# A change to a kernel

A Trainium2 kernel in raw Bass. Each change is traced through the code before it is run; then its result is given, and at the end why.

## The inputs

From the reference program:

~~~python
D_MODEL = 1024
BATCH = 1
SEQ = 128
DEPTH = 2
DEC_BATCH = 1
DEC_SEQ = 512
PAST_LEN = 128
GRID_W = 64
N_HEADS = 16
N_KV_HEADS = 4
HEAD_DIM = D_MODEL // N_HEADS
Q_W = N_HEADS * HEAD_DIM
KV_W = N_KV_HEADS * HEAD_DIM
AXIS_DIM = HEAD_DIM // 2
ROPE_THETA = 10000.0
Q_BLOCK = 128
D_CONV = D_MODEL // 2
CONV_K = 31
N_EXPERTS = 16
N_GROUPS = 4
EXPERTS_PER_GROUP = N_EXPERTS // N_GROUPS
TOP_K = 2
D_EXPERT = D_MODEL // 4
IN_W = Q_W + 2 * KV_W + 2 * D_CONV + 2 * D_MODEL
EPS = 1e-6
kernel_name = "hybrid_prefix_diffusion_gqa_conformer_moe_step"
_drawn_inputs = setup_inputs
def setup_inputs(seed: int = 0) -> dict:
    key = jax.random.key(seed)
    ks = jax.random.split(key, 32)
    f32 = jnp.float32
    def nrm(k, shape, scale):
        return jax.random.normal(k, shape, f32) * scale
    D = D_MODEL
    return {
        'x_prompt': nrm(ks[0], (BATCH, SEQ, D), 1.0),
        'x_sample': nrm(ks[1], (DEC_BATCH, DEC_SEQ, D), 1.0),
        'cache_k': nrm(ks[2], (DEC_BATCH, DEPTH, PAST_LEN, N_KV_HEADS, HEAD_DIM), 1.0),
        'cache_v': nrm(ks[3], (DEC_BATCH, DEPTH, PAST_LEN, N_KV_HEADS, HEAD_DIM), 1.0),
        'c': nrm(ks[4], (DEC_BATCH, D), 1.0),
        'c_ctx': nrm(ks[5], (D,), 1.0),
        'norm1_g': 1.0 + nrm(ks[6], (DEPTH, D), 0.02),
        'w_ada': nrm(ks[7], (DEPTH, D, 6 * D), 0.5 * D ** -0.5),
        'b_ada': nrm(ks[8], (DEPTH, 6 * D), 0.02),
        'w_in': nrm(ks[9], (DEPTH, D, IN_W), D ** -0.5),
        'q_norm_g': 1.0 + nrm(ks[10], (DEPTH, HEAD_DIM), 0.02),
        'k_norm_g': 1.0 + nrm(ks[11], (DEPTH, HEAD_DIM), 0.02),
        'w_attn_o': nrm(ks[12], (DEPTH, Q_W, D), Q_W ** -0.5),
        'conv_w': nrm(ks[13], (DEPTH, CONV_K, D_CONV), CONV_K ** -0.5),
        'conv_b': nrm(ks[14], (DEPTH, D_CONV), 0.02),
        'conv_ln_g': 1.0 + nrm(ks[15], (DEPTH, D_CONV), 0.02),
        'conv_ln_b': nrm(ks[16], (DEPTH, D_CONV), 0.02),
        'w_conv_o': nrm(ks[17], (DEPTH, D_CONV, D), D_CONV ** -0.5),
        'w_out': nrm(ks[18], (DEPTH, D, D), D ** -0.5),
        'norm2_g': 1.0 + nrm(ks[19], (DEPTH, D), 0.02),
        'w_router': nrm(ks[20], (D, N_EXPERTS), D ** -0.5),
        'router_bias': nrm(ks[21], (N_EXPERTS,), 0.01),
        'w_gate': nrm(ks[22], (DEPTH, N_EXPERTS, D, D_EXPERT), D ** -0.5),
        'w_up': nrm(ks[23], (DEPTH, N_EXPERTS, D, D_EXPERT), D ** -0.5),
        'w_down': nrm(ks[24], (DEPTH, N_EXPERTS, D_EXPERT, D), D_EXPERT ** -0.5),
        'final_norm_g': 1.0 + nrm(ks[25], (D,), 0.02),
    }
def setup_inputs(seed=0):
    import zlib
    import numpy as np
    out = dict(_drawn_inputs(seed))
    spreads = {}
    factors = {'cache_k': 3.371,
     'cache_v': 2.797,
     'q_norm_g': 3.439,
     'conv_ln_g': 3.364,
     'conv_ln_b': 6.157,
     'final_norm_g': 2.795}
    for name, (base, spread) in spreads.items():
        noise = np.random.default_rng([zlib.crc32(name.encode()), seed]).standard_normal(out[name].shape)
        drawn = base * np.exp(spread * noise) if base else spread * noise
        out[name] = __import__('jax').numpy.asarray(drawn.astype(out[name].dtype))
    for name, factor in factors.items():
        out[name] = (out[name] * factor).astype(out[name].dtype)
    return out
~~~

## The kernel

This version passes the check below. Parts that the changes do not touch are left out, as marked.

~~~python
from contextlib import ExitStack
import numpy as np
import concourse.bass as bass
from concourse import mybir
F32, F32R = mybir.dt.float32, mybir.dt.float32r
U32, I32 = mybir.dt.uint32, mybir.dt.int32
ALU, ACT, AX = mybir.AluOpType, mybir.ActivationFunctionType, mybir.AxisListType
P = 128
D = 1024
DEPTH = 2
KC = D // P
LT, NT = 4, 5
# ... lines 13 to 21 left out
UNIT = 2048
CW = PAD + NLAT + PAD + PAD + P + PAD
CO = CW - 2 * PAD
CTX0 = NLAT + 2 * PAD
MAXT = (2 * NTOK) // P + NE + 1
SKIP = 1 << 20
# ... lines 28 to 43 stand in the diff
        self.section = "before"
        self.count = {"before": {}, "layer": {}, "after": {}}
        self.events = {}
        self.alias = {}
        self.banks = {}
    def raised(self, sem, event, by):
        n = self.count[self.section].get(sem, 0) + by
        self.count[self.section][sem] = n
        if event is not None:
            assert event not in self.events or self.section == "before", event
            self.events[event] = (sem, self.section, n)
    def order_drains(self):
# ... lines 56 to 64 stand in the diff
        before = self.known.count["before"].get(sem, 0)
        per = self.known.count["layer"].get(sem, 0)
        if section == "before":
            return sem, n
        if section == "after":
            return sem, before + DEPTH * per + n
        if l is None:
            return sem, before + (DEPTH - 1) * per + n
        n += before - (per if previous else 0)
        assert n > 0, event
        return sem, l * per + n
class Counts:
    def __init__(self, ledger, sems):
        self.led, self.sems, self.l, self.steps = ledger, sems, None, 0
    def at(self, *event, previous=False):
        if self.led.known is None:
            return self.sems("uncounted"), 1
        sem, value = self.led.value(event, self.l, previous)
        return self.sems(sem), value
    def up(self, sem, *event, by=1):
        self.led.raised(sem, event or None, by)
        return self.sems(sem), by
    def step(self):
        self.steps += 1
        return self.up("v_step", "v", self.steps)
    def bank(self, name):
        return self.led.banks.get(name, 0) if self.led.known is None else self.led.known.banks[name]
    def filled(self, name):
        return self.up(f"psum_full{self.bank(name)}", "filled", name)
    def drained(self, name):
        return self.up(f"psum_drained{self.bank(name)}", "drained", name)
# ... lines 96 to 99 left out
def _build(nc, io, out, ledger, ctx):
    semd = {}
    def sems(name):
        if name not in semd:
            semd[name] = ctx.enter_context(nc.semaphore(name))
        return semd[name]
    base = (nc.sbuf_base + 63) // 64 * 64
    KB = 1024
    R_RAW = base
    R_W = R_RAW + 16 * KB
    R_Q = R_W + 32 * KB
    R_U = R_Q + 20 * KB
    R_A = R_U + 40 * KB
# ... lines 113 to 115 left out
    def at(name, shape, dt, offset):
        return nc.alloc_sbuf_tensor_at(name, shape, dt, offset=offset)
    def const(name, shape, dt=F32):
        n = int(np.prod(shape[1:])) * 4
        t = at(name, shape, dt, top[0])
        top[0] += (n + 31) // 32 * 32
        assert top[0] <= nc.sbuf_usable_end, name
        return t
    raw = at("raw", [P, 2, UNIT], F32, R_RAW)
    raw_x = [at(f"raw_x{i}", [P, UNIT], F32, R_A + (68 + 8 * i) * KB) for i in range(2)]
    w_hi = at("w_hi", [P, 2, UNIT], F32R, R_W)
    w_lo = at("w_lo", [P, 2, UNIT], F32R, R_W + 16 * KB)
# ... lines 128 to 192 left out
        return t
# ... lines 194 to 200 stand in the diff
    rq = at("rq", [P, 2, LT, DH], F32, R_A + 69 * KB)
# ... lines 202 to 204 left out
    mcol = const("mcol", [P, 2, 2, KC])
    n1col = const("n1col", [P, KC])
# ... lines 207 to 217 left out
    cmax = const("cmax", [P, GQ])
# ... lines 219 to 226 stand in the diff
    rb = const("rb", [P, NE])
# ... lines 228 to 249 left out
    rows = routed("rows", [P, 2, NT, 4], U32)
# ... lines 251 to 253 left out
    wrow = routed("wrow", [P, 1], F32)
# ... lines 255 to 261 stand in the diff
    mod_d = dram("mod_d", (2, 6 * D))
    h_d = dram("h_d", (NTOK, D))
    ha_d = dram("ha_d", (NTOK, D))
# ... lines 265 to 271 left out
        def take(self, name, bank=None):
# ... lines 273 to 276 left out
    fills = Banks()
    MM3 = ((0, 0), (0, 1), (1, 0))
# ... lines 279 to 292 stand in the diff
    @block.tensor
    def _(eng):
        T = Counts(ledger, sems)
        last = {}
        def fill(name, bank=None):
            b = fills.take(name, bank)
            if b in last:
# ... lines 300 to 334 stand in the diff
                    b = fill(("uT", c, part))
                    for i, t in enumerate(tiles):
                        ins = nc.tensor.transpose(ps[:, b, i * P:(i + 1) * P], xn[:, t, c * P:(c + 1) * P], ident[:, :])
# ... lines 338 to 340 left out
            for nu in range(3):
                bs = [fill(("qkv", nu, t)) for t in range(NT)]
                for kh in range(2):
                    n = U_QKV + 2 * nu + kh
                    eng.wait_ge(*T.at("w_lo", n))
# ... lines 346 to 439 left out
            for h in range(NH):
# ... lines 441 to 443 left out
                p_transposes(h, 0)
# ... lines 445 to 465 stand in the diff
                ctx_scores(h + 1)
# ... lines 467 to 475 stand in the diff
                    b = fill(("cvT", t))
                    c0 = t * P if t < LT else CTX0
# ... lines 478 to 480 left out
            for b8 in range(KC):
                if b8 == KC - 1:
                    conv_tokens()
                eng.wait_ge(*T.at("w_lo", gate_units(b8)[0]))
# ... lines 485 to 506 left out
            for nh in range(2):
                bs = [fill(("wo", nh, t)) for t in range(NT)]
                for kh in range(2):
                    n = U_OUT + 2 * nh + kh
                    eng.wait_ge(*T.at("w_lo", n))
                    s = (n) % 2
                    for t in range(NT):
                        for c in range(4):
                            k = kh * 4 + c
                            for w, x in MM3:
                                ins = mm(ps[:, bs[t], :], (m_hi, m_lo)[x][:, k, t * P:(t + 1) * P],
                                         (w_hi, w_lo)[w][:, s, c * 512:(c + 1) * 512],
                                         start=(k == 0 and w + x == 0), stop=(k == 7 and w == 1))
                        if kh == 1:
# ... lines 521 to 528 stand in the diff
                    b = fill(("u2T", t, i), (2 * t + i) % 6)
# ... lines 530 to 534 left out
            for t in range(NT + 1):
                if t < NT:
                    u2_transposes(t)
                if t >= 1:
# ... lines 539 to 543 left out
                    for k in range(KC):
                        ins = mm(ps[:, rbank, (t - 1) * NE:t * NE], u2_t[:, (t - 1) % 2, k, :], wr[:, k, :],
                                 start=(k == 0), stop=(k == KC - 1))
                    if t == NT:
# ... lines 548 to 560 stand in the diff
            eng.sem_inc(sems("passed_T"), 1)
            g0 = eng.value_load(start_i[0:1, NE + 1:NE + 2], min_val=1, max_val=DEPTH * MAXT)
# ... lines 563 to 569 left out
            for e in range(NE):
                eng.wait_ge(*T.at("w_lo", U_MOE + 3 * e + 1))
                eng.sem_inc(sems("passed_T"), 1)
# ... lines 573 to 575 left out
                with eng.Fori(lo, hi) as j:
# ... lines 577 to 590 left out
                    eng.wait_ge(*T.at("w_lo", U_MOE + 3 * e + 2))
# ... lines 592 to 599 left out
    def used(n):
# ... lines 601 to 607 stand in the diff
            return ("filled", (("gtc", "ao")[i % 2], i // 2, 1))
        if n < U_OUT:
            return ("filled", ("co", 2 * (n - U_CO) + 1, 1))
# ... lines 611 to 619 stand in the diff
            return KC * P
        if U_CO <= n < U_OUT:
            return CCH * 256
        return UNIT
    A_hs = h_d.rearrange("(t p) d -> p t d", p=P)
# ... lines 625 to 640 stand in the diff
                    eng.wait_ge(*S.at("drained", ("ao", KC - 1, 1)))
                else:
                    eng.wait_ge(*S.at(*raw_free(n - 4)))
                for i, (dst, src) in enumerate(pieces):
# ... lines 645 to 656 stand in the diff
                    load(n, (r(n, 4), io["w_in"][l, kh * 512:(kh + 1) * 512, nu * 512:(nu + 1) * 512].rearrange("(c p) n -> p c n", p=P)))
            for j in range(CCH):
                n = U_GLU + j
# ... lines 660 to 667 stand in the diff
                           io["w_in"][l, :, c0 + b8 * P:c0 + (b8 + 1) * P].rearrange("(c p) n -> p c n", p=P))
                          for i, c0 in enumerate((GATE0, GATE0 + D))))
# ... lines 670 to 678 left out
            def load_gate_up(e):
                for kh in range(2):
                    n = U_MOE + 3 * e + kh
                    load(n, *((r(n, 4)[:, :, i * DE:(i + 1) * DE],
# ... lines 683 to 690 stand in the diff
                n = U_MOE + 3 * e + 2
                load(n, (r(n, 2), io["w_down"][l, e, :, :].rearrange("(c p) n -> p c n", p=P)))
# ... lines 693 to 699 left out
    def _(eng):
        A = Counts(ledger, sems)
        act = nc.scalar.activation
# ... lines 703 to 718 stand in the diff
                eng.wait_ge(*A.at("w_raw", n))
                act(expert_half(n, 1), raw_of(n), ACT.Copy).then_inc(*A.up("a_hi", "w_hi", n))
            for t in range(NT):
                eng.wait_ge(*A.at("h", t, previous=True))
# ... lines 723 to 725 left out
            eng.wait_ge(*A.at("ss1", NT - 1))
# ... lines 727 to 733 stand in the diff
                    b = A.bank(("uT", c, part))
                    act(u_hi[:, c, c0:c0 + n], ps[:, b, 0:n], ACT.Identity,
                              bias=mcol[:, part, 0, c:c + 1], scale=mcol[:, part, 1, c:c + 1]).then_inc(*A.up("a_u", "u_hi", c, part))
            eng.wait_ge(*A.at("h_stored", NT - 1, previous=True))
            for nu in range(3):
                if nu == 2:
                    eng.wait_ge(*A.at("q_hss"))
                    act(hrs[:, :, 0:NH], hss[:, :, 0:NH], ACT.Sqrt, bias=eps[:, :], scale=1.0 / DH).then_inc(*A.up("a_ss", "q_hstd"))
# ... lines 742 to 780 left out
            def exps(h, t):
# ... lines 782 to 789 left out
                ins = act(probs[:, h % 2, t, :].rearrange("p (a b) -> p a b", a=2), ps[:, b0:b0 + 2, 0:HALF], ACT.Exp,
                          bias=nmax[:, h % 2, t:t + 1], accum_out=rsum[:, h % 2, t:t + 1])
# ... lines 792 to 877 left out
            for c in range(CCH):
                if c >= 2:
                    eng.wait_ge(*A.at("c_lo", c - 2))
                for part, (c0, n) in enumerate(((0, NLAT), (NLAT, P))):
                    eng.wait_ge(*A.at("filled", ("cT", c, part)))
                    b = A.bank(("cT", c, part))
                    act(c_f[:, c % 2, c0:c0 + n], ps[:, b, 0:n], ACT.Silu, bias=lnb[:, c:c + 1], scale=lng[:, c:c + 1]).then_inc(*A.drained(("cT", c, part)))
                eng.wait_ge(*A.at("drained", ("cT", c, 1)))
                act(c_hi[:, c, :], c_f[:, c % 2, :], ACT.Copy).then_inc(*A.up("a_c", "c_hi", c))
            for j in range(N_CO):
                hi(U_CO + j + 2)
                for b8 in (2 * j, 2 * j + 1):
                    eng.wait_ge(*A.at("merged", b8))
# ... lines 891 to 896 stand in the diff
            for i in range(2):
                eng.dma_start(a2_row[:, i, :], mod_d[i:i + 1, SC2:SC2 + D].broadcast_to([P, D])).then_inc(*A.up("rows_in", by=16))
                eng.dma_start(b2_row[:, i, :], mod_d[i:i + 1, SH2:SH2 + D].broadcast_to([P, D])).then_inc(*A.up("rows_in", by=16))
            eng.dma_start(n2_row[:, :], io["norm2_g"][bass.ds(l, 1), :].broadcast_to([P, D])).then_inc(*A.up("rows_in", "n2_in", by=16))
# ... lines 901 to 943 left out
            for e in range(NE):
# ... lines 945 to 952 stand in the diff
                    if e >= 1:
                        eng.wait_ge(sems("gu_full"), n0 + lo + 1)
                        eng.wait_ge(*A.at("w_lo", U_MOE + 3 * (e - 1) + 2))
# ... lines 956 to 960 left out
                else:
                    eng.wait_ge(*A.at("w_lo", U_MOE + 3 * (e - 1) + 2))
# ... lines 963 to 976 left out
            for t in range(NT):
                eng.dma_start(y_in[:, t, :, :], y_d.rearrange("(x t p) d -> t p x d", p=P, x=2)[t]).then_inc(*A.up(f"y_in{t}", "y_in", t, by=16))
    @block.vector
    def _(eng):
        V = Counts(ledger, sems)
        v = nc.vector
        ledger.section = "before"
        v.memset(tbase[:, 0:1], 1.0).then_inc(*V.up("v_pre"))
        v.memset(tbase[:, 1:2], 0.0).then_inc(*V.up("v_pre", "tbase"))
# ... lines 986 to 991 stand in the diff
            def lo(n):
                eng.wait_ge(*V.at("w_hi", n))
                ins = v.tensor_tensor(expert_half(n, 0), raw_of(n), expert_half(n, 1).bitcast(F32), ALU.subtract)
                ins.then_inc(*V.up("v_lo", "w_lo", n))
            eng.wait_ge(*V.at("std1"))
            v.reciprocal(rstd[:, 0:NT], std[:, 0:NT]).then_inc(*V.step())
            eng.wait_ge(*V.at("v", V.steps))
# ... lines 999 to 1024 stand in the diff
                    eng.wait_ge(*V.at("filled", ("uT", c, part)))
# ... lines 1026 to 1028 left out
                    v.tensor_scalar(u_tmp[:, c % 2, c0:c0 + n], ps[:, b, 0:n], mcol[:, part, 1, c:c + 1],
                                               mcol[:, part, 0, c:c + 1], ALU.mult, ALU.add).then_inc(*V.drained(("uT", c, part)))
# ... lines 1031 to 1193 left out
            def output(h):
# ... lines 1195 to 1198 left out
                v.tensor_tensor(o_t[x * DH:(x + 1) * DH, 0:LT, h // 2, :],
                                ps[0:DH, b, :].rearrange("p (t n) -> p t n", t=LT), osb[:, :].rearrange("p (t n) -> p t n", t=LT), ALU.add).then_inc(*V.drained(("O", h)))
# ... lines 1201 to 1206 left out
            for h in range(NH):
                if h + 1 < NH and (h + 1) % 2 == 0:
# ... lines 1209 to 1216 stand in the diff
                probs_lo(h, 2)
                maxima(h + 1, 1)
# ... lines 1219 to 1225 left out
                ctx_normalise(h + 1)
# ... lines 1227 to 1232 stand in the diff
                                      o_hi[:, k, :].rearrange("p (t n) -> p t n", t=NT).bitcast(F32), ALU.subtract).then_inc(*V.up("v_oh", *(("o_split",) if k == KC - 1 else ())))
# ... lines 1234 to 1260 left out
            for b8 in range(KC):
                for k, c in taps[b8 * share:(b8 + 1) * share]:
                    src = glu[:, c, k:k + CO]
# ... lines 1264 to 1422 left out
            src = 1
            for d in (1, 2, 4, 8):
# ... lines 1425 to 1428 left out
                src = dst
# ... lines 1430 to 1444 left out
            for x in range(2):
                v.tensor_copy(rows[:, x, :, 0], tokid[:, :]).then_inc(*V.step())
                v.tensor_scalar(rows[:, x, :, 1], tokid[:, :], float(x * NTOK), None, ALU.add).then_inc(*V.step())
                v.tensor_copy(rows[:, x, :, 2].bitcast(F32), wsel[:, x, :]).then_inc(*V.step())
                v.memset(rows[:, x, :, 3], 0).then_inc(*V.step())
                k = V.steps
            v.tensor_tensor(tbase[:, 1:2], start[:, NE:NE + 1], start[:, NE + 2:NE + 3], ALU.add).then_inc(*V.step())
            v.scalar_tensor_tensor(out=tbase[:, 0:1], in0=start[:, NE:NE + 1], scalar=1.0, in1=start[:, NE + 1:NE + 2], op0=ALU.add, op1=ALU.add).then_inc(*V.step())
# ... lines 1453 to 1460 stand in the diff
            n0 = eng.value_load(start_i[0:1, NE + 2:NE + 3], min_val=0, max_val=DEPTH * MAXT)
# ... lines 1462 to 1496 left out
        V.l = None
        ledger.section = "after"
# ... lines 1499 to 1507 left out
        A = Counts(ledger, sems)
        ledger.section = "after"
# ... lines 1510 to 1517 left out
    def _(eng):
        G = Counts(ledger, sems)
        g_ = nc.gpsimd
        ledger.section = "before"
        def dma(dst, src, sem, *event):
            eng.dma_start(dst, src).then_inc(*G.up(sem, *event, by=16))
        dma(craw[:, :, :], io["c_cols"], "g_in", "c_loaded")
        dma(h_cur[:, :, :], io["x_all"].rearrange("(t p) d -> p t d", p=P), "x_in", "x_in")
        dma(wr[:, :, :], io["w_router"].rearrange("(c p) e -> p c e", p=P), "g_in2")
# ... lines 1527 to 1532 stand in the diff
        g_.memset(tri[:, :], 1.0).then_inc(*G.up("g_c", "tri0"))
        g_.memset(ye[:, :], 0.0).then_inc(*G.up("g_c"))
        eng.wait_ge(*G.at("tri0"))
        eng.sem_inc(sems("passed_G"), 1)
        g_.affine_select(out=tri[:, :], in_=tri[:, :], compare_op=ALU.is_ge, fill=0.0, base=-1, pattern=[[1, P]], channel_multiplier=-1).then_inc(*G.up("g_c", "tri"))
        g_.affine_select(out=ident[:, :], in_=ident[:, :], compare_op=ALU.not_equal, fill=1.0, base=0, pattern=[[-1, P]], channel_multiplier=1).then_inc(*G.up("g_c", "ident_g"))
        g_.iota(iot[:, :], pattern=[[1, NE]], base=0, channel_multiplier=0, allow_small_or_imprecise_dtypes=True).then_inc(*G.up("g_c"))
        g_.iota(grpof[:, :], pattern=[[1, NG], [0, EPG]], base=0, channel_multiplier=0, allow_small_or_imprecise_dtypes=True).then_inc(*G.up("g_c"))
        g_.iota(tokid[:, :], pattern=[[P, NT]], base=0, channel_multiplier=1, allow_small_or_imprecise_dtypes=True).then_inc(*G.up("g_c"))
        g_.memset(blank[:, :, :], 0).then_inc(*G.up("g_c", "blank0"))
        eng.wait_ge(*G.at("blank0"))
        eng.sem_inc(sems("passed_G"), 1)
# ... lines 1545 to 1551 stand in the diff
            eng.dma_start(tab_d.rearrange("(p g) f -> p g f", p=P)[:, g, :], blank[:, g, :]).then_inc(sems("y_sent"), 16)
# ... lines 1553 to 1583 stand in the diff
                k = size(n)
                g_.tensor_tensor(w_lo[:, n % 2, 0:k], raw[:, n % 2, 0:k], w_hi[:, n % 2, 0:k].bitcast(F32), ALU.subtract).then_inc(*G.up("g_lo", "w_lo", n))
# ... lines 1586 to 1594 left out
            eng.sem_inc(sems("passed_G"), 1)
            eng.wait_ge(*G.at("std1"))
            eng.sem_inc(sems("passed_G"), 1)
            dma(kr[:, 0, :], io["cache_k"][0, l].rearrange("s h d -> s (h d)"), "cache")
            dma(vr[:, 0, :], io["cache_v"][0, l].rearrange("s h d -> s (h d)"), "cache", "cache_loaded")
# ... lines 1600 to 1613 stand in the diff
            dma(out["new_v"][0, l].rearrange("s h d -> s (h d)"), vr[:, 5, :], "out_kv", "kv_out")
# ... lines 1615 to 1632 stand in the diff
            eng.sem_inc(sems("passed_G"), 1)
            eng.wait_ge(*G.at("blanked"))
            eng.sem_inc(sems("passed_G"), 1)
            for x in range(2):
                for t in range(NT):
                    eng.indirect_dma_start(out=tab_d, out_offset=bass.IndirectOffsetOnAxis(ap=slot_u[:, x, t:t + 1], axis=0),
                                                 in_=rows[:, x, t, :], in_offset=None, bounds_check=MAXT * P - 1, oob_is_err=False).then_inc(*G.up("tab_st", "tab_row", x, t, by=16))
            eng.wait_ge(*G.at("tab_row", 1, NT - 1))
            eng.sem_inc(sems("passed_G"), 1)
# ... lines 1642 to 1644 left out
            eng.sem_inc(sems("passed_G"), 1)
            eng.wait_ge(*G.at("u2_out"))
# ... lines 1647 to 1654 stand in the diff
                eng.wait_ge(sems(sem), value)
                eng.sem_inc(sems("passed_G"), 1)
            def gather(j):
                at_j = tab[:, bass.ds(j, 1), 0] if not isinstance(j, int) else tab[:, j:j + 1, 0]
                g_.tensor_copy(gidx[:, :], at_j).then_inc(sems("g_idx"), 1)
# ... lines 1660 to 1682 left out
                eng.sem_inc(sems("passed_G"), 1)
                dma(h_d[t * P:(t + 1) * P, :], h_cur[:, t, :], "h_st", "h_stored", t)
        ledger.section = "after"
        G.l = None
# ... lines 1687 to 1689 left out
            eng.sem_inc(sems("passed_G"), 1)
# ... lines 1691 to 1695 left out
        eng.sem_inc(sems("passed_G"), 1)
        eng.wait_ge(*G.at("y_out", NT - 1))
        eng.sem_inc(sems("passed_G"), 1)
        eng.wait_ge(*G.at("kv_out"))
        eng.sem_inc(sems("passed_G"), 1)
# ... lines 1701 to 1711 left out
def kernel(**inputs):
# ... lines 1713 to 1729 left out
    def program(ledger):
        nc = bacc.Bacc("TRN2", target_bir_lowering=False, num_devices=1)
        io = {k: nc.dram_tensor(f"in_{k}", x.shape, mybir.dt.from_np(x.dtype), kind="ExternalInput").ap() for k, x in arrays.items()}
# ... lines 1733 to 1741 left out
~~~

## The check

Each version is built for the chip and then run in the instruction-level simulator with its race detector on. The run must end, and the outputs must be finite and agree with the reference within bounds. A version can fail by a data race, a semaphore race, a deadlock, NaN or inf, wrong values, a read of memory that it has not written, or a refusal by the build. The simulator fills memory that was never written with NaN and refuses most reads of bytes that still belong to an earlier tile. The race detector takes semaphore waits and drains, with what follows from them, as order. Queue order serves between TensorE's matmuls and transposes, except in the row-tile case below; on another engine it does not order a compute instruction's write after an earlier compute instruction's read, whatever the distance. It also counts as data races, when nothing orders them, two engines on one PSUM bank and 32-partition quadrant, reads included; two matmuls from different row tiles of one tiling mode into one bank and quadrant; and two Pool instructions in which different Q7 cores both read or both write the same 16 partitions, the cores being counted from each operand's start partition. A wait on an engine's compute instruction covers its earlier compute instructions. Most reads of SBUF or PSUM bytes last written under another tensor's name are refused, padding included.

## Change 1, to the kernel above

~~~diff
--- before.py
+++ after.py
@@ -28,16 +28,19 @@
 Q0, K0, GA0, GB0 = 0, QW, QW + 2 * KVW, QW + 2 * KVW + DC
 GATE0 = QW + 2 * KVW + 2 * DC
 SH1, SC1, G1, SH2, SC2, G2 = (i * D for i in range(6))
-N_ADA1, N_QKV, N_GLU, N_ADA2, N_GATE, N_CO, N_OUT, N_ADA3 = 8, 6, 4, 12, 16, 4, 4, 4
-U_QKV = N_ADA1
+N_QKV, N_GLU, N_ADA, N_GATE, N_CO, N_OUT = 6, 4, 24, 16, 4, 4
+U_QKV = 0
 U_GLU = U_QKV + N_QKV
-U_ADA2 = U_GLU + N_GLU
-U_GATE = U_ADA2 + N_ADA2
+U_ADA = U_GLU + N_GLU
+U_GATE = U_ADA + N_ADA
 U_CO = U_GATE + N_GATE
 U_OUT = U_CO + N_CO
-U_ADA3 = U_OUT + N_OUT
-U_MOE = U_ADA3 + N_ADA3
+U_MOE = U_OUT + N_OUT
 N_UNITS = U_MOE + 3 * NE
+MODW = 4 * 512
+NJ = MODW // 512
+MOD_ORDER = (1, 2, 0)
+ADA_HEADS = N_ADA // 2
 class Ledger:
     def __init__(self, known=None):
         self.known = known
@@ -56,9 +59,9 @@
         n = {}
         for name, b in self.banks.items():
             if ("drained", name) in self.events:
-                n[b] = n.get(b, 0) + 1
                 sem, section, _ = self.events["drained", name]
-                self.events["drained", name] = (sem, section, n[b])
+                n[section, b] = n.get((section, b), 0) + 1
+                self.events["drained", name] = (sem, section, n[section, b])
     def value(self, event, l, previous):
         event = self.known.alias.get(event, event)
         sem, section, n = self.known.events[event]
@@ -194,7 +197,7 @@
     ident = const("ident", [P, P])
     ones = const("ones", [P, P])
     tri = const("tri", [P, P])
-    cs = const("cs", [P, 2, KC])
+    cs = const("cs", [P, KC, 32])
     craw = const("craw", [P, 2, KC])
     cosr = const("cosr", [P, LT, DH])
     sinr = const("sinr", [P, LT, DH])
@@ -219,8 +222,8 @@
     csum = const("csum", [P, GQ])
     bst = const("bst", [P, NT, 6])
     bag = const("bag", [P, NT, 2])
-    adab = at("adab", [2, 2, 512], F32, R_W + 24 * KB)
-    mrow = at("mrow", [2, 2, 512], F32, R_W + 28 * KB)
+    adab = at("adab", [P, 2, 512], F32, R_W + 24 * KB)
+    mrow = at("mrow", [P, 2, 512], F32, R_W + 28 * KB)
     osb = const("osb", [DH, NLAT])
     oscb = const("oscb", [DH, P])
     wr = const("wr", [P, KC, NE])
@@ -255,7 +258,6 @@
     ctxp = const("ctxp", [P, 2, P])
     cpt_hi = const("cpt_hi", [P, 2, P], F32R)
     cpt_lo = const("cpt_lo", [P, 2, P], F32R)
-    mrt = const("mrt", [32, P])
     ps = ctx.enter_context(nc.psum_tensor("ps", [P, 8, 512], F32))
     def dram(name, shape, dt=F32):
         return nc.dram_tensor(name, shape, dt, kind="Internal").ap()
@@ -279,14 +281,13 @@
     def ALIAS(event, of):
         ledger.alias[event] = of
     def slot_of(n):
-        return (n + 2) % 4 if n < U_QKV else n % 2 if n < U_MOE else (n - U_MOE + 2) % 4
+        return n % 2 if n < U_MOE else (n - U_MOE + 2) % 4
+    def raw_slot(s):
+        return raw[:, s, :] if s < 2 else raw_x[s - 2][:, :]
     def raw_of(n):
-        s = slot_of(n)
-        return raw[:, s, :] if s < 2 else raw_x[s - 2][:, :]
-    def ada_unit(u):
-        if u < N_ADA1:
-            return u
-        return U_ADA2 + u - N_ADA1 if u < N_ADA1 + N_ADA2 else U_ADA3 + u - N_ADA1 - N_ADA2
+        return raw_slot(slot_of(n))
+    def mod_slot(g):
+        return 0 if g == "first" else MOD_ORDER.index(g) % 2
     def gate_units(b):
         return U_GATE + 2 * b, U_GATE + 2 * b + 1
     block = ctx.enter_context(nc.Block())
@@ -300,35 +301,36 @@
                 eng.wait_ge(*T.at("drained", last[b]))
             last[b] = name
             return b
+        mm = nc.tensor.matmul
+        def ada(g, k, src, ready):
+            b = fill(("ada", g), 7) if k == 0 else fills.of["ada", g]
+            eng.wait_ge(*ready)
+            for j in range(NJ):
+                ins = mm(ps[32 * j:32 * j + 32, b, :], cs[:, k, :], src[:, j * 512:(j + 1) * 512], start=(k == 0), stop=(k == KC - 1))
+            if k < KC - 1:
+                ins.then_inc(*T.up("ada_used", "ada_used", g, k))
+            else:
+                ins.then_inc(*T.filled(("ada", g)))
+        def mod_columns(g):
+            b = fill(("mT", g))
+            eng.wait_ge(*T.at("drained", ("ada", g)))
+            for m in range(4):
+                ins = nc.tensor.transpose(ps[:, b, m * P:(m + 1) * P], mrow[:, mod_slot(g), m * P:(m + 1) * P], ident[:, :])
+            ins.then_inc(*T.filled(("mT", g)))
         ledger.section = "before"
         eng.wait_ge(*T.at("ident"))
         eng.wait_ge(*T.at("cs"))
+        for k in range(KC):
+            ada("first", k, raw_slot(k % 4), T.at("w_first", k))
+        mod_columns("first")
         for name in ("y_full", "gu_full"):
             eng.sem_inc(sems(name), 1)
         ledger.section = "layer"
-        mm = nc.tensor.matmul
         with eng.Fori(0, DEPTH) as l:
             T.l = l
-            def ada(u, rows, bank=None):
-                j, kh = divmod(u, 2)
-                b = fill(("ada", j), bank) if kh == 0 and rows[0] == 0 else fills.of["ada", j]
-                if rows[0] == 0:
-                    eng.wait_ge(*T.at("w_raw", ada_unit(u)))
-                for c in rows:
-                    k = kh * 4 + c
-                    ins = mm(ps[0:2, b, :], cs[:, :, k], raw_of(ada_unit(u))[:, c * 512:(c + 1) * 512], start=(k == 0), stop=(k == 7))
-                if rows[-1] == 3:
-                    if kh == 0:
-                        ins.then_inc(*T.up("ada_used", "ada_used", u))
-                    else:
-                        ins.then_inc(*T.filled(("ada", j)))
-            for u in range(N_ADA1):
-                ada(u, range(4))
-            b = fill(("mcol",))
-            eng.wait_ge(*T.at("mrt"))
-            eng.sem_inc(sems("passed_T"), 1)
-            ins = nc.tensor.transpose(ps[:, b, 0:32], mrt[:, :], ident[0:32, 0:32])
-            ins.then_inc(*T.filled(("mcol",)))
+            def ada_of(u):
+                g, k = divmod(u, KC)
+                ada(MOD_ORDER[g], k, raw_of(U_ADA + u), T.at("w_raw", U_ADA + u))
             eng.wait_ge(*T.at("xn"))
             for c in range(KC):
                 for part, tiles in ((0, range(LT)), (1, (LT,))):
@@ -445,21 +447,17 @@
                 p_transposes(h, 1)
                 if h:
                     ctx_values(h - 1)
-                u = N_ADA1 + h
-                modulating = u < N_ADA1 + N_ADA2
-                if modulating:
-                    ada(u, (0,), 7)
+                if h < ADA_HEADS:
+                    ada_of(2 * h)
                 scores(h + 1, 0)
                 p_transposes(h, 2)
                 values(h, 0)
                 scores(h + 1, 1)
-                if modulating:
-                    ada(u, (1,))
                 p_transposes(h, 3)
                 values(h, 1)
                 scores(h + 1, 2)
-                if modulating:
-                    ada(u, (2,))
+                if h < ADA_HEADS:
+                    ada_of(2 * h + 1)
                 p_transposes(h, 4)
                 values(h, 2)
                 scores(h + 1, 3)
@@ -467,9 +465,8 @@
                 ctx_transpose(h)
                 values(h, 3)
                 values(h, 4)
-                if modulating:
-                    ada(u, (3,))
             ctx_values(NH - 1)
+            mod_columns(0)
             def conv_tokens():
                 eng.wait_ge(*T.at("cv"))
                 for t in range(NT):
@@ -521,8 +518,6 @@
                             ins.then_inc(*T.filled(("wo", nh, t)))
                     if kh == 0:
                         ins.then_inc(*T.up("w_used", "w_used", n))
-            for u in range(N_ADA1 + N_ADA2, N_ADA1 + N_ADA2 + 2):
-                ada(u, range(4), 7)
             def u2_transposes(t):
                 eng.wait_ge(*T.at("u2", t))
                 for i in range(2):
@@ -548,13 +543,11 @@
                         ins.then_inc(*T.filled(("router",)))
                     else:
                         ins.then_inc(*T.up("u2t_used", "u2t_used", t - 1))
-            ada(N_ADA1 + N_ADA2 + 2, range(4), 0)
             eng.wait_ge(*T.at("mask"))
             b = fill(("place",))
             mm(ps[:, b, 0:NT * NE], tri[:, :], cnt[:, :, :].rearrange("p t e -> p (t e)"), start=True, stop=True)
             ins = mm(ps[:, b, 256:256 + NT * NE], ones[:, :], cnt[:, :, :].rearrange("p t e -> p (t e)"), start=True, stop=True)
             ins.then_inc(*T.filled(("place",)))
-            ada(N_ADA1 + N_ADA2 + 3, range(4), 0)
             for b in range(8):
                 eng.wait_ge(*T.at("drained", last[b]))
             eng.wait_ge(*T.at("starts"))
@@ -601,7 +594,7 @@
         if n < U_GLU:
             i = n - U_QKV
             return ("w_used", n) if i % 2 == 0 else ("filled", ("qkv", i // 2, NT - 1))
-        if n < U_ADA2:
+        if n < U_ADA:
             return ("filled", ("ga", n - U_GLU, 1))
         if n < U_CO:
             i = n - U_GATE
@@ -611,9 +604,9 @@
         i = n - U_OUT
         return ("w_used", n) if i % 2 == 0 else ("filled", ("wo", i // 2, NT - 1))
     def raw_free(n):
-        if n < U_QKV or U_ADA2 <= n < U_GATE or U_ADA3 <= n < U_MOE:
-            u = [ada_unit(u) for u in range(N_ADA1 + N_ADA2 + N_ADA3)].index(n)
-            return ("ada_used", u) if u % 2 == 0 else ("filled", ("ada", u // 2))
+        if U_ADA <= n < U_GATE:
+            g, k = divmod(n - U_ADA, KC)
+            return ("ada_used", MOD_ORDER[g], k) if k < KC - 1 else ("filled", ("ada", MOD_ORDER[g]))
         return ("w_lo", n)
     def size(n):
         if U_GATE <= n < U_CO and (n - U_GATE) % 2 == 1:
@@ -625,16 +618,22 @@
     @block.sync
     def _(eng):
         S = Counts(ledger, sems)
+        ledger.section = "before"
+        for k in range(KC):
+            if k >= 4:
+                eng.wait_ge(*S.at("ada_used", "first", k - 4))
+            eng.dma_start(raw_slot(k % 4), io["w_ada"][0, k * P:(k + 1) * P, 0:MODW]).then_inc(*S.up(f"w_first{k % 4}", "w_first", k, by=16))
         ledger.section = "layer"
         with eng.Fori(0, DEPTH) as l:
             S.l = l
             def load(n, *pieces):
-                if n < 4:
-                    eng.wait_ge(*S.at("w_lo", N_UNITS - 4 + n, previous=True))
-                elif n < U_QKV:
-                    eng.wait_ge(*S.at(*raw_free(n - 4)))
+                if n < 2:
+                    eng.wait_ge(*S.at("w_lo", N_UNITS - 2 + n, previous=True))
+                    eng.wait_ge(*S.at("ada_used", "first", 4 + n))
                 elif n < U_MOE:
                     eng.wait_ge(*S.at(*raw_free(n - 2)))
+                    if n >= U_ADA + 2 * KC and n < U_GATE:
+                        eng.sem_inc(sems("passed_S"), 1)
                 elif n < U_MOE + 2:
                     eng.wait_ge(*S.at("filled", ("cT", CCH - 1, 1)))
                     eng.sem_inc(sems("passed_S"), 1)
@@ -645,12 +644,6 @@
                     eng.dma_start(dst, src).then_inc(*S.up(f"w_raw{slot_of(n)}", *(("w_raw", n) if i == len(pieces) - 1 else ()), by=16))
             def r(n, c):
                 return raw_of(n)[:, 0:size(n) if n < U_MOE else UNIT].rearrange("p (c n) -> p c n", c=c)
-            def load_ada(u):
-                j, kh = divmod(u, 2)
-                n = ada_unit(u)
-                load(n, (r(n, 4), io["w_ada"][l, kh * 512:(kh + 1) * 512, j * 512:(j + 1) * 512].rearrange("(c p) n -> p c n", p=P)))
-            for u in range(N_ADA1):
-                load_ada(u)
             for nu in range(3):
                 for kh in range(2):
                     n = U_QKV + 2 * nu + kh
@@ -660,8 +653,11 @@
                 load(n, *((r(n, KC)[:, :, i * P:(i + 1) * P],
                            io["w_in"][l, :, c0 + j * P:c0 + (j + 1) * P].rearrange("(c p) n -> p c n", p=P))
                           for i, c0 in enumerate((GA0, GB0))))
-            for u in range(N_ADA1, N_ADA1 + N_ADA2):
-                load_ada(u)
+            for u in range(N_ADA):
+                g, k = divmod(u, KC)
+                of = l if MOD_ORDER[g] else DEPTH - 1 - l
+                c0 = MOD_ORDER[g] * MODW
+                load(U_ADA + u, (raw_of(U_ADA + u), io["w_ada"][of, k * P:(k + 1) * P, c0:c0 + MODW]))
             for b8 in range(KC):
                 n = gate_units(b8)[0]
                 load(n, *((r(n, KC)[:, :, i * P:(i + 1) * P],
@@ -683,8 +679,6 @@
                                io[w][l, e, kh * 512:(kh + 1) * 512, :].rearrange("(c p) n -> p c n", p=P))
                               for i, w in enumerate(("w_gate", "w_up"))))
             load_gate_up(0)
-            for u in range(N_ADA1 + N_ADA2, N_ADA1 + N_ADA2 + N_ADA3):
-                load_ada(u)
             for e in range(NE):
                 if e > 0:
                     load_gate_up(e)
@@ -703,16 +697,16 @@
         ledger.section = "before"
         eng.wait_ge(*A.at("eps"))
         eng.wait_ge(*A.at("c_loaded"))
-        act(cs[:, :, :], craw[:, :, :], ACT.Silu).then_inc(*A.up("a_pre", "cs"))
+        act(cs[:, :, 0:2].rearrange("p k i -> p i k"), craw[:, :, :], ACT.Silu).then_inc(*A.up("a_pre", "cs"))
         ledger.section = "layer"
         with eng.Fori(0, DEPTH) as l:
             A.l = l
             def hi(n):
-                if n >= U_ADA3:
+                if n >= U_MOE:
                     return
                 eng.wait_ge(*A.at("w_raw", n))
                 if n >= U_QKV + 2:
-                    eng.wait_ge(*A.at(*used(n - 2 if n >= U_GATE + 2 or n < U_GATE else n - 2 - N_ADA2)))
+                    eng.wait_ge(*A.at(*used(n - 2 if n >= U_GATE + 2 or n < U_GATE else n - 2 - N_ADA)))
                 k = size(n)
                 act(w_hi[:, n % 2, 0:k], raw[:, n % 2, 0:k], ACT.Copy).then_inc(*A.up("a_hi", "w_hi", n))
             def hi_expert(n):
@@ -727,7 +721,7 @@
             act(std[:, 0:NT], ssq[:, 0:NT], ACT.Sqrt, bias=eps[:, :], scale=1.0 / D).then_inc(*A.up("a_ss", "std1"))
             for n in range(U_QKV, U_QKV + 2):
                 hi(n)
-            eng.wait_ge(*A.at("acol"))
+            eng.wait_ge(*A.at("acol", previous=True))
             for c in range(KC):
                 for part, (c0, n) in enumerate(((0, NLAT), (NLAT, P))):
                     eng.wait_ge(*A.at("filled", ("uT", c, part)))
@@ -891,6 +885,8 @@
                     act(m_hi[:, b8, :], m_t[:, b8, :], ACT.Copy).then_inc(*A.up("a_m", "m_hi", b8))
             eng.wait_ge(*A.at("filled", ("co", KC - 1, 1)))
             eng.wait_ge(*A.at("m_lo", KC - 1))
+            eng.wait_ge(*A.at("mod_out", 1))
+            eng.wait_ge(*A.at("mod_out", 2))
             for i in range(2):
                 eng.dma_start(g1_row[:, i, :], mod_d[i:i + 1, G1:G1 + D].broadcast_to([P, D])).then_inc(*A.up("rows_in", by=16))
             eng.dma_start(h_in[:, :, :], A_hs).then_inc(*A.up("rows_in", "h_in", by=16))
@@ -945,8 +941,6 @@
                 lo = eng.value_load(start_i[0:1, e:e + 1], min_val=0, max_val=MAXT - 2)
                 hi_g = eng.value_load(start_i[0:1, e + 1:e + 2], min_val=0, max_val=MAXT - 2)
                 if e == 1:
-                    for j in (10, 11):
-                        eng.wait_ge(*A.at("mod_out", j))
                     for i in range(2):
                         eng.dma_start(g2_row[:, i, :], mod_d[i:i + 1, G2:G2 + D].broadcast_to([P, D])).then_inc(*A.up("g2_in", "g2_in", i, by=16))
                 if e + 1 < NE:
@@ -986,6 +980,25 @@
         eng.sem_inc(*V.up("v_lo", by=4))
         eng.wait_ge(*V.at("x_in"))
         eng.sem_inc(*V.up("v_h", by=NT))
+        def modulation(g):
+            eng.wait_ge(*V.at("filled", ("ada", g)))
+            b = V.bank(("ada", g))
+            eng.wait_ge(*V.at("ada_bias", g))
+            if g == 0:
+                eng.wait_ge(*V.at("mod_out", 1))
+            v.tensor_tensor(mrow[:, mod_slot(g), :], ps[:, b, :], adab[:, mod_slot(g), :], ALU.add).then_inc(*V.drained(("ada", g)))
+        def mod_columns(g, scaled):
+            eng.wait_ge(*V.at("filled", ("mT", g)))
+            b = V.bank(("mT", g))
+            v.tensor_copy(mcol[:, :, :, :].rearrange("p i x (h m) -> p i (x h) m", m=4),
+                          ps[:, b, :].rearrange("p (m j i) -> p i j m", m=4, j=NJ)[:, 0:2, :, :]).then_inc(*V.drained(("mT", g)))
+            eng.wait_ge(*V.at("drained", ("mT", g)))
+            eng.wait_ge(*V.at(scaled))
+            for i in range(2):
+                ins = v.scalar_tensor_tensor(out=mcol[:, i, 1, :], in0=mcol[:, i, 1, :], scalar=1.0, in1=n1col[:, :], op0=ALU.add, op1=ALU.mult)
+                ins.then_inc(*V.up("v_acol", *((("acol",) if g == 0 else ("acol_first",)) if i == 1 else ())))
+        modulation("first")
+        mod_columns("first", "n1_first")
         ledger.section = "layer"
         with eng.Fori(0, DEPTH) as l:
             V.l = l
@@ -999,26 +1012,7 @@
             for t in range(NT):
                 ins = v.tensor_scalar(xn[:, t, :], h_cur[:, t, :], rstd[:, t:t + 1], None, ALU.mult)
                 ins.then_inc(*V.up("v_xn", *(("xn",) if t == NT - 1 else ())))
-            def modulation(j):
-                eng.wait_ge(*V.at("filled", ("ada", j)))
-                b = V.bank(("ada", j))
-                eng.wait_ge(*V.at("ada_bias", j))
-                if j >= 2:
-                    eng.wait_ge(*V.at("mod_out", j - 2))
-                v.tensor_tensor(mrow[:, j % 2, :], ps[0:2, b, :], adab[:, j % 2, :], ALU.add).then_inc(*V.drained(("ada", j)))
-            for j in range(4):
-                modulation(j)
-            eng.wait_ge(*V.at("filled", ("mcol",)))
-            b = V.bank(("mcol",))
-            eng.wait_ge(*V.at("n1_loaded"))
-            v.tensor_copy(mcol[:, :, :, :].rearrange("p a b c -> p (a b c)"), ps[:, b, 0:32]).then_inc(*V.drained(("mcol",)))
-            eng.wait_ge(*V.at("drained", ("mcol",)))
-            v.tensor_scalar(mcol[:, :, 1, :], mcol[:, :, 1, :], 1.0, None, ALU.add).then_inc(*V.step())
-            eng.wait_ge(*V.at("v", V.steps))
-            for i in range(2):
-                ins = v.tensor_tensor(mcol[:, i, 1, :], mcol[:, i, 1, :], n1col[:, :], ALU.mult)
-                ins.then_inc(*V.up("v_acol", *(("acol",) if i == 1 else ())))
-            eng.wait_ge(*V.at("acol"))
+            eng.wait_ge(*V.at("acol", previous=True))
             for c in range(KC):
                 for part, (c0, n) in enumerate(((0, NLAT), (NLAT, P))):
                     eng.wait_ge(*V.at("u_hi", c, part))
@@ -1209,8 +1203,8 @@
                     q_lo((h + 1) // 2)
                 probs_lo(h, 0)
                 probs_lo(h, 1)
-                if h % 2 == 0 and 2 <= h <= 12:
-                    modulation(3 + h // 2)
+                if h in (4, 8, 12):
+                    modulation(MOD_ORDER[h // 4 - 1])
                 if h:
                     ctx_output(h - 1)
                 maxima(h + 1, 0)
@@ -1227,6 +1221,7 @@
                 ctx_lo(h)
                 output(h)
             ctx_output(NH - 1)
+            mod_columns(0, "n1_loaded")
             for k in range(KC):
                 eng.wait_ge(*V.at("o_hi", k))
                 v.tensor_tensor(o_lo[:, k, :].rearrange("p (t n) -> p t n", t=NT), o_t[:, :, k, :],
@@ -1453,8 +1448,6 @@
             k2 = V.steps
             ALIAS(("rank",), ("v", k2))
             eng.wait_ge(*V.at("v", k2))
-            modulation(10)
-            modulation(11)
             eng.wait_ge(*V.at("u2_out"))
             eng.sem_inc(sems("passed_V"), 1)
             g0 = eng.value_load(start_i[0:1, NE + 1:NE + 2], min_val=1, max_val=DEPTH * MAXT)
@@ -1527,6 +1520,7 @@
         dma(rb[:, :], io["router_bias"].rearrange("(a e) -> a e", a=1).broadcast_to([P, NE]), "g_in2")
         dma(cosr[:, :, :], io["cos"].rearrange("(t p) d -> p t d", p=P), "g_in2")
         dma(sinr[:, :, :], io["sin"].rearrange("(t p) d -> p t d", p=P), "g_in2", "wr_loaded")
+        g_.memset(cs[:, :, :], 0.0).then_inc(*G.up("g_c"))
         g_.memset(eps[:, :], EPS).then_inc(*G.up("g_c", "eps"))
         g_.memset(ident[:, :], 0.0).then_inc(*G.up("g_c", "id0"))
         g_.memset(ones[:, :], 1.0).then_inc(*G.up("g_c", "ones"))
@@ -1545,7 +1539,20 @@
         g_.memset(blank[:, :, 1:2], SKIP).then_inc(*G.up("g_c", "blank1"))
         eng.wait_ge(*G.at("blank1"))
         eng.sem_inc(sems("passed_G"), 1)
-        g_.memset(mrt[:, :], 0.0).then_inc(*G.up("g_c", "ident"))
+        g_.memset(adab[:, :, :], 0.0).then_inc(*G.up("g_c", "ident"))
+        eng.wait_ge(*G.at("ident"))
+        eng.sem_inc(sems("passed_G"), 1)
+        def bias(g, of):
+            src = io["b_ada"][of, (0 if g == "first" else g) * MODW:((0 if g == "first" else g) + 1) * MODW].rearrange("(j n) -> j n", j=NJ)
+            for i in range(2):
+                dma(adab[i:P:32, mod_slot(g), :], src, f"ada_b{g}", *(("ada_bias", g) if i else ()))
+        def modulation(g):
+            eng.wait_ge(*G.at("drained", ("ada", g)))
+            eng.sem_inc(sems("passed_G"), 1)
+            for i in range(2):
+                dma(mod_d[i, g * MODW:(g + 1) * MODW].rearrange("(j n) -> j n", j=NJ), mrow[i:P:32, mod_slot(g), :], f"mod_st{g}", *(("mod_out", g) if i else ()))
+        bias("first", 0)
+        dma(n1col[:, :], io["n1_cols"][0], "g_n1f", "n1_first")
         for t in range(NT):
             dma(h_d[t * P:(t + 1) * P, :], io["x_all"][t * P:(t + 1) * P, :], "h_st")
         for g in (slice(0, 1), slice(1, MAXT)):
@@ -1553,31 +1560,17 @@
         ledger.section = "layer"
         with eng.Fori(0, DEPTH) as l:
             G.l = l
-            def bias(j):
-                if j >= 2:
-                    eng.wait_ge(*G.at("drained", ("ada", j - 2)))
-                    eng.sem_inc(sems("passed_G"), 1)
-                for i in range(2):
-                    dma(adab[i:i + 1, j % 2, :], io["b_ada"][bass.ds(l, 1), j * 512:(j + 1) * 512], f"ada_b{j % 2}", *(("ada_bias", j) if i else ()))
-            def modulation(j):
-                eng.wait_ge(*G.at("drained", ("ada", j)))
-                eng.sem_inc(sems("passed_G"), 1)
-                dma(mod_d[:, j * 512:(j + 1) * 512], mrow[:, j % 2, :], f"mod_st{j % 2}", "mod_out", j)
-            bias(0)
-            bias(1)
-            dma(n1col[:, :], io["n1_cols"][l], "g_n1", "n1_loaded")
-            for j in range(4):
-                modulation(j)
-                if j + 2 < 4:
-                    bias(j + 2)
-            eng.wait_ge(*G.at("mod_out", 2))
+            eng.wait_ge(*G.at("acol", previous=True))
             eng.sem_inc(sems("passed_G"), 1)
-            eng.wait_ge(*G.at("mod_out", 3))
-            eng.sem_inc(sems("passed_G"), 1)
-            for i in range(2):
-                dma(mrt[i * 16:(i + 1) * 16, :], mod_d[i, 0:2 * D].rearrange("(r p) -> r p", p=P), "mrt", *(("mrt",) if i else ()))
+            dma(n1col[:, :], io["n1_cols"][DEPTH - 1 - l], "g_n1", "n1_loaded")
             def lo(n):
                 eng.wait_ge(*G.at("w_hi", n))
+                if n == U_QKV + 1:
+                    eng.wait_ge(*G.at("filled", ("mT", "first")))
+                    eng.sem_inc(sems("passed_G"), 1)
+                if n == U_GATE + 1:
+                    eng.wait_ge(*G.at("filled", ("mT", 0)))
+                    eng.sem_inc(sems("passed_G"), 1)
                 if n >= U_MOE:
                     g_.tensor_tensor(expert_half(n, 0), raw_of(n), expert_half(n, 1).bitcast(F32), ALU.subtract).then_inc(*G.up("g_lo", "w_lo", n))
                     return
@@ -1600,14 +1593,17 @@
             eng.wait_ge(sems("y_sent"), 32)
             eng.sem_inc(sems("passed_G"), 1)
             dma(tab_d.rearrange("(p g) f -> p g f", p=P), blank[:, :, :], "g_blank", "blanked")
-            for n in range(U_QKV + 2, U_ADA2):
+            for n in range(U_QKV + 2, U_ADA):
                 lo(n)
             eng.wait_ge(*G.at("h_stored", NT - 1, previous=True))
             eng.sem_inc(sems("passed_G"), 1)
-            eng.wait_ge(*G.at(*used(U_ADA2 - 1)))
+            eng.wait_ge(*G.at(*used(U_ADA - 1)))
             eng.sem_inc(sems("passed_G"), 1)
-            bias(4)
-            bias(5)
+            g_.memset(adab[:, :, :], 0.0).then_inc(*G.up("g_c", "adab_zero"))
+            eng.wait_ge(*G.at("adab_zero"))
+            eng.sem_inc(sems("passed_G"), 1)
+            bias(1, l)
+            bias(2, l)
             eng.wait_ge(*G.at("k_done", LT))
             eng.sem_inc(sems("passed_G"), 1)
             dma(out["new_k"][0, l].rearrange("s h d -> s (h d)"), kr[:, 5, :], "out_kv")
@@ -1615,18 +1611,11 @@
             eng.wait_ge(*G.at("kv_out"))
             eng.sem_inc(sems("passed_G"), 1)
             g_.memset(ssq[:, 6:7], 0.0).then_inc(*G.up("g_c", "kv_free"))
-            for j in range(4, 10):
-                modulation(j)
-                if j + 2 < 10:
-                    bias(j + 2)
-            eng.wait_ge(*G.at("mod_out", 8))
-            eng.wait_ge(*G.at("mod_out", 9))
-            for n in range(U_GATE, U_ADA3):
+            modulation(1)
+            bias(0, DEPTH - 1 - l)
+            modulation(2)
+            for n in range(U_GATE, U_MOE):
                 lo(n)
-            eng.wait_ge(*G.at(*used(U_ADA3 - 1)))
-            eng.sem_inc(sems("passed_G"), 1)
-            bias(10)
-            bias(11)
             for n in range(U_MOE, U_MOE + 2):
                 lo(n)
             eng.wait_ge(*G.at("rank"))
@@ -1647,8 +1636,6 @@
             eng.sem_inc(sems("passed_G"), 1)
             eng.wait_ge(*G.at("ha_out"))
             eng.sem_inc(sems("passed_G"), 1)
-            modulation(10)
-            modulation(11)
             g0 = eng.value_load(start_i[0:1, NE + 1:NE + 2], min_val=1, max_val=DEPTH * MAXT)
             n0 = eng.value_load(start_i[0:1, NE + 2:NE + 3], min_val=0, max_val=DEPTH * MAXT)
             def wait_apart(sem, value):
~~~

### Trace

1. Inventory, in diff order.
- Constants: U_QKV=0, U_GLU=6, U_ADA=10, U_GATE=34, U_CO=50, U_OUT=54, U_MOE=58. MODW=2048, NJ=4, MOD_ORDER=(1,2,0).
- `order_drains` counts per (section, bank).
- `cs` becomes [P,KC,32]. `adab` and `mrow` become [P,2,512] at R_W+24 KB and R_W+28 KB. `mrt` goes.
- `slot_of`, `raw_slot` and `mod_slot` (first→0, 1→0, 2→1, 0→0) change.
- TensorE: `ada` writes four 32-row column tiles of bank 7; `mod_columns` makes four transposes; "first" moves before the loop; 24 units run in heads 0-11.
- `used`, `raw_free` and the sync loads: `w_first0..3` and contiguous w_ada rows.
- ScalarE: `cs` layout, `hi` limits, `acol` with previous, new `mod_out` 1 and 2 waits before the row loads; the 10/11 waits go.
- VectorE: `modulation` and `mod_columns`; calls at h=4, 8, 12; a column update after the heads.
- GpSimd: memsets of `cs` and `adab`, strided bias and `mod_d` DMAs, new waits inside `lo`; the `mod_out` 8 and 9 waits are removed.

2. Are the new matmuls legal? `ps[32 * j:32 * j + 32, b, :]` with `cs[:, k, :]` has M=32 and output starts 0, 32, 64, 96, each its own column tile, with N=512 in one bank. The PSUM page of the Trainium skill makes the `first_mm` region bank × quadrant, so the four starts at k=0 do not clear each other. All 128 partitions of the bank are written, so VectorE's full-height read is defined. Columns 2-31 of `cs` come from the memset, which precedes `eps` in the `g_c` counts, and ScalarE waits on `eps` before its Silu.

3. Does the column layout match? After transposing block m, output column m*128+32j+i holds row i of j at 512j+128m+p. The view "p (m j i) -> p i j m" cut to i<2 gives [P,2,4,4]. The output view has (x h)=j and (h m)=the 128-chunk, so j=0,1 are SH1 and j=2,3 SC1. Group 0 holds exactly those. The in-place (SC1+1)*n1 waits on the copy's drained event. Values agree.

4. Semaphore values. `v_acol` rises 2 before the loop and 2 a layer, so `acol` with previous gives 2+2-2=2 at l=0 and 4 at l=1, which is the prior column update each time. Drained counts now restart per section, and `value` adds the before count. That matches.

5. Can bank 7 deadlock? Units 0-7 run in heads 0-3 and `filled ada 1` comes at h=3. At h=4 TensorE's `fill(("ada", 2), 7)` waits on VectorE's `modulation(1)`, placed after `probs_lo(4,1)`, whose scores were issued earlier. At h=12 `modulation(0)` waits on `mod_out 1`, which GpSimd issues after drained ada 1 and `kv_out`. No cycle shows in the printed lines.

6. Raw slots. Loads n=0,1 wait on the last two expert units, whose slots (46+2)%4=0 and 1 agree, and on `ada_used first` 4 and 5. Loads 10 and 11 wait on `w_lo` 8 and 9; 12 waits on `ada_used` (1,0); 34 waits on `ada_used` (0,6); 35 waits on `filled ada 0`. U_MOE+2=60 is slot 0 and waits on raw_free(56), also slot 0. `hi(34)` waits on used(8). These close. Ordering of other tensors over `raw_x` lies partly in lines left out.

7. The overlay needs bytes. `w_lo` is R_W+16 to 32 KB per partition, so slot 1 is 24-32 KB: `adab` at 24-28, `mrow` slot 0 at 28-30, `mrow` slot 1 at 30-32. Before the layer, VectorE reads `adab` and TensorE reads `mrow` slot 0; `lo(1)` waits on `filled mT first`, which follows both. At mid-layer `memset(adab)` follows used(9), the last reader of slot 1; `modulation` follows `ada_bias`. Both directions are ordered there, and every partition of `adab` is written under its own name before VectorE reads it.

8. The other direction after the heads: who still reads `mrow` when `w_lo` slot 1 is written? The readers are the mT 0 transposes (slot 0), DMA `modulation(1)` (slot 0) and DMA `modulation(2)` (slot 1, rows 32j and 32j+1). `lo(35)` waits on `filled mT 0`. That follows drained ada 0, and VectorE's `if g == 0` wait covers `mod_out 1`. So slot 0 is closed. Nothing in that chain waits on `mod_out 2`: `mod_st2` is its own semaphore.

9. Does `lo(35)` actually reach slot 1 of `mrow`? For odd gate units `size` returns KC*P=1024 elements, 4 KB, hence 24-28 KB: only `adab`. Units 51 and 53 have CCH*256=1024 too, also 24-28 KB. So the suspicion fails for these units.

10. Unit 55 (U_OUT+1) has `size` UNIT=2048, so `w_lo[:, 1, 0:2048]` covers 24-32 KB on all partitions, including `mrow` slot 1. Its GpSimd waits are only `w_hi` 55, as `lo` prints them. ScalarE issues that in `hi(U_CO + j + 2)` at j=3, 50+5=55, inside the loop. Its `eng.wait_ge(*A.at("mod_out", 2))` comes after that loop. `hi(55)` itself waits on `w_raw` 55 and used(53), a `co` fill.

11. Could another route cover it? GpSimd now goes straight from `modulation(2)` to the `lo` loop; the removed `mod_out` 8 and 9 waits were what held it. No DMA is issued after `modulation(2)` and before `lo(55)`, so no later completion stands in. `ada_b0` belongs to a DMA issued earlier and says nothing of this one. VectorE waits only on `mod_out 1`. Sync's printed loads wait on raw buffers and fills. The DMA page of the Trainium skill makes only the full completion increment show that a DMA is done; issue on the GpSimd queue is not completion. So the DMA read of `mrow[i:P:32, 1, :]` and the Pool write of `w_lo` slot 1 are unordered by the printed lines. The long time between them gives no order. Lines left out of ScalarE and VectorE could hold a wait, but none printed does.

12. Remaining places. `n1col` reloading waits on the prior `acol`. `bias(0)` follows drained ada 1. ScalarE's row loads wait on `mod_out` 1 and 2, so `mod_d` is ordered. `mcol` is rewritten after VectorE has waited on every `u_hi`. `DEPTH - 1 - l` as an index rests on builder arithmetic that is not printed.

13. Forecast: shapes, values and counts hold, and no hang or refusal shows. The fault expected first is the unit-55 write over `mrow` slot 1 while the group-2 store has no wait ahead of it, already in layer 0. A data race is the likely report; a pass would need an order through lines left out.

Verdict before the run: it fails with a data race (chance of passing: 24 in 100).

### Result

The version failed with a data race.

~~~text
RaceCondition: Single-core race (core 0)
WRITE(w_lo_53) without proper synchronization with prior op READ(mrow_146) that updates mod_st2 to 16, but this WRITE only waited on mod_st2 >= 0. The prior op is SDMA packets on SWDGE queue 0 (qPoolDynamic) engines 8,9,10,11 (#36 on engine 0).
Prior Instruction I-16162 :  PL DMACopy out=[dt.float32@mod_d_set+4096:[[512, 4], [1, 512]]] in=[dt.float32@mrow_146_set+512:[[32768, 4], [1, 512]]] queue=qPoolDynamic mode=Copy oob_is_err=True cce_op=AluOpType.bypass single_packet=False ant_dge_precooked=False  update:S[mod_st2]+=16
Current Instruction I-16257 :  PL TensorTensor wait:S[a_hi]>=R[Pool_tmp_16254] out=[dt.float32r@w_lo_53_set+2048:[[4096, 128], [1, 2048]]] in=[dt.float32@raw_49_set+2048:[[4096, 128], [1, 2048]], dt.float32@w_hi_52_set+2048:[[4096, 128], [1, 2048]]] op=AluOpType.subtract  update:S[g_lo]++1
~~~

## Trying a fix

Steps 10 and 11 found this fault. The prior READ(mrow_146) at +512 is the group-2 store with `mod_st2`; the WRITE(w_lo_53) at +2048, 2048 elements wide, is unit 55. GpSimd needs the completion of `mod_out` 2 before that write; group 1 already has VectorE's wait.

~~~diff
--- before.py
+++ after.py
@@ -1615,4 +1615,6 @@
             bias(0, DEPTH - 1 - l)
             modulation(2)
+            eng.wait_ge(*G.at("mod_out", 2))
+            eng.sem_inc(sems("passed_G"), 1)
             for n in range(U_GATE, U_MOE):
                 lo(n)
~~~

Both group-2 stores add 16 to `mod_st2`, so the wait asks for 32 in layer 0 and 64 in layer 1, the full completions. They are issued before it, after drained ada 2, so no cycle arises, and the next layer's increments are issued after the wait. `passed_G` is raised as elsewhere. The remaining risk is a later fault that the stop at unit 55 hid, likely around `mod_d`, `raw_x` or the second layer. Chance of passing: 73 in 100.

The patched version passed the check.

The run confirms that the wait closes the reported race and that no later fault shows, though the patched version was not run on a chip. The patch cures the fault and restores the place of the removed waits. It gives up a possible overlap of the group-2 stores with `lo(34)` to `lo(54)`, since only `lo(55)` first needs the order.

## Why change 1 failed

The deciding rule is that an engine's write over bytes which a DMA reads must be ordered after that read, by a wait on the DMA's full completion count or by other waits or drains from which the end of the read follows. Issue order on the same queue does not give that order, and nothing else here did. It comes from the message, with the Trainium skill's DMA page. In the passing kernel `eng.wait_ge(*G.at("mod_out", 8))` and the same for 9 protected these lines. A chip could store overwritten modulation rows; the long gap probably makes that rare.

The trace in hindsight. The forecast was right. Step 10 decided it, with the bytes of unit 55 and the late place of ScalarE's `mod_out` 2 wait. Step 9 had rightly cleared units 35, 51 and 53. The result settles step 11's doubt that left-out lines might hold a wait: the write had waited on `mod_st2 >= 0`. Step 13's layer 0 is likely, since the count reaches 16 with the first store, but the message names no layer. Step 6 leaves part of the `raw_x` ordering, and step 12 the `DEPTH - 1 - l` index, to unprinted material; the patched version, which keeps both, passed.

To carry over. When a change removes waits on DMA stores out of a buffer that shares bytes with a later operand, compute for each later writer the bytes it covers, and find the completion wait ahead of the first one that reaches the stored slot.
